# Fixed padding tiles added at the base of both sides of the SBUF allocation

A Trainium2 kernel in Tile, reviewed for correctness before it was run.

## The reference

~~~python
import jax, jax.numpy as jnp
from jax import lax
import numpy as np
D_MODEL = 1024
BATCH = 1
SEQ = 2048
DEPTH = 1
N_MIXERS = 4
HEAD_DIM = 64
FOX_HEADS = D_MODEL // HEAD_DIM
SB_HEADS = D_MODEL // HEAD_DIM
Q_BLOCK = 128
GM_CHUNK = 128
GM_WIDTH = D_MODEL
GM_GROUPS = 8
GM_GROUP_DIM = GM_WIDTH // GM_GROUPS
CONV_WIDTH = 31
FFN_HIDDEN = -(-8 * D_MODEL // (3 * 256)) * 256
DN_ALPHA = (2.0 * DEPTH) ** 0.25
DN_BETA = (8.0 * DEPTH) ** -0.25
N_GM = (DEPTH + 3) // N_MIXERS
N_FOX = (DEPTH + 2) // N_MIXERS
N_SB = (DEPTH + 1) // N_MIXERS
N_CV = DEPTH // N_MIXERS
LN_EPS = 1e-5
NEG_INF = -1e30
kernel_name = "hybrid_interleaved_gmlp_fox_stickbreak_conformer"
def _layer_norm(x, g, b):
    xf = x.astype(jnp.float32)
    mu = jnp.mean(xf, axis=-1, keepdims=True)
    xc = xf - mu
    var = jnp.mean(xc * xc, axis=-1, keepdims=True)
    return (xc * lax.rsqrt(var + LN_EPS) * g + b).astype(x.dtype)
def _gmlp_mixer(h, w_in, b_in, ln_g, ln_b, w_s, b_s, w_out):
    B, S, _ = h.shape
    z = jax.nn.gelu(h @ w_in + b_in, approximate=False)
    u, v = jnp.split(z, 2, axis=-1)
    v = _layer_norm(v, ln_g, ln_b)
    nc = S // GM_CHUNK
    v5 = v.reshape(B, nc, GM_CHUNK, GM_GROUPS, GM_GROUP_DIM)
    causal = jnp.tril(jnp.ones((GM_CHUNK, GM_CHUNK), dtype=w_s.dtype))
    w_m = w_s * causal
    sv = jnp.einsum('gts,bnsgc->bntgc', w_m, v5) + b_s.T[None, None, :, :, None]
    y = u * sv.reshape(B, S, GM_WIDTH)
    return y @ w_out
def _fox_mixer(h, w_in, b_f, w_out):
    B, S, D = h.shape
    H = FOX_HEADS
    scale = HEAD_DIM ** -0.5
    proj = h @ w_in
    q, k, v, f_logit = jnp.split(proj, [D, 2 * D, 3 * D], axis=-1)
    to_heads = lambda t: t.reshape(B, S, H, HEAD_DIM).transpose(0, 2, 1, 3)
    q, k, v = to_heads(q), to_heads(k), to_heads(v)
    log_f = jax.nn.log_sigmoid((f_logit + b_f).astype(jnp.float32))
    F = jnp.cumsum(log_f, axis=1).transpose(0, 2, 1)
    nb = S // Q_BLOCK
    kpos = jnp.arange(S)
    qb = q.reshape(B, H, nb, Q_BLOCK, HEAD_DIM).transpose(2, 0, 1, 3, 4)
    Fb = F.reshape(B, H, nb, Q_BLOCK).transpose(2, 0, 1, 3)
    pb = kpos.reshape(nb, Q_BLOCK)
    def block(args):
        q_blk, F_blk, q_pos = args
        s = jnp.einsum('bhqd,bhkd->bhqk', q_blk, k).astype(jnp.float32) * scale
        s = s + F_blk[..., None] - F[:, :, None, :]
        s = jnp.where(kpos[None, :] <= q_pos[:, None], s, NEG_INF)
        p = jax.nn.softmax(s, axis=-1).astype(v.dtype)
        return jnp.einsum('bhqk,bhkd->bhqd', p, v)
    o = lax.map(block, (qb, Fb, pb))
    o = o.transpose(1, 0, 3, 2, 4).reshape(B, S, D)
    return o @ w_out
def _stick_breaking_mixer(h, w_in, w_out):
    B, S, D = h.shape
    H = SB_HEADS
    scale = HEAD_DIM ** -0.5
    q, k, v = jnp.split(h @ w_in, 3, axis=-1)
    to_heads = lambda t: t.reshape(B, S, H, HEAD_DIM).transpose(0, 2, 1, 3)
    q, k, v = to_heads(q), to_heads(k), to_heads(v)
    nb = S // Q_BLOCK
    kpos = jnp.arange(S)
    qb = q.reshape(B, H, nb, Q_BLOCK, HEAD_DIM).transpose(2, 0, 1, 3, 4)
    pb = kpos.reshape(nb, Q_BLOCK)
    def block(args):
        q_blk, q_pos = args
        z = jnp.einsum('bhqd,bhkd->bhqk', q_blk, k).astype(jnp.float32) * scale
        mask = kpos[None, :] < q_pos[:, None]
        log_beta = jax.nn.log_sigmoid(z)
        log_1m = jnp.where(mask, jax.nn.log_sigmoid(-z), 0.0)
        rest = lax.cumsum(log_1m, axis=3, reverse=True) - log_1m
        a = jnp.where(mask, jnp.exp(log_beta + rest), 0.0).astype(v.dtype)
        return jnp.einsum('bhqk,bhkd->bhqd', a, v)
    o = lax.map(block, (qb, pb))
    o = o.transpose(1, 0, 3, 2, 4).reshape(B, S, D)
    return o @ w_out
def _conformer_conv_mixer(h, w_in, b_in, dw, dw_b, ln_g, ln_b, w_out, b_out):
    D = h.shape[-1]
    a, g = jnp.split(h @ w_in + b_in, 2, axis=-1)
    y = a * jax.nn.sigmoid(g)
    y = lax.conv_general_dilated(
        y, dw[:, None, :], window_strides=(1,), padding=[(CONV_WIDTH - 1, 0)],
        dimension_numbers=('NWC', 'WIO', 'NWC'), feature_group_count=D) + dw_b
    y = jax.nn.silu(_layer_norm(y, ln_g, ln_b))
    return y @ w_out + b_out
def _swiglu(h, w_in, w_out):
    g, u = jnp.split(h @ w_in, 2, axis=-1)
    return (jax.nn.silu(g) * u) @ w_out
def setup_inputs(seed: int = 0) -> dict:
    key = jax.random.key(seed)
    ks = iter(jax.random.split(key, 40))
    D = D_MODEL
    f32 = jnp.float32
    nrm = lambda shape, s: jax.random.normal(next(ks), shape, f32) * s
    gain = lambda shape: 1.0 + nrm(shape, 0.02)
    return {
        "x": nrm((BATCH, SEQ, D), 1.0),
        "c": nrm((BATCH, D), 1.0),
        "mod_w": nrm((DEPTH, D, 6 * D), 0.1 * D ** -0.5),
        "mod_b": nrm((DEPTH, 6 * D), 0.01),
        "ln1_g": gain((DEPTH, D)),
        "ln1_b": nrm((DEPTH, D), 0.02),
        "ln2_g": gain((DEPTH, D)),
        "ln2_b": nrm((DEPTH, D), 0.02),
        "ffn_w_in": nrm((DEPTH, D, 2 * FFN_HIDDEN), D ** -0.5),
        "ffn_w_out": nrm((DEPTH, FFN_HIDDEN, D), FFN_HIDDEN ** -0.5 * DN_BETA),
        "gm_w_in": nrm((N_GM, D, 2 * GM_WIDTH), D ** -0.5),
        "gm_b_in": nrm((N_GM, 2 * GM_WIDTH), 0.02),
        "gm_ln_g": gain((N_GM, GM_WIDTH)),
        "gm_ln_b": nrm((N_GM, GM_WIDTH), 0.02),
        "gm_w_s": nrm((N_GM, GM_GROUPS, GM_CHUNK, GM_CHUNK), 0.5 * GM_CHUNK ** -0.5),
        "gm_b_s": gain((N_GM, GM_GROUPS, GM_CHUNK)),
        "gm_w_out": nrm((N_GM, GM_WIDTH, D), GM_WIDTH ** -0.5 * DN_BETA),
        "fox_w_in": nrm((N_FOX, D, 3 * D + FOX_HEADS), D ** -0.5),
        "fox_b_f": jax.random.uniform(next(ks), (N_FOX, FOX_HEADS), f32, 1.0, 4.0),
        "fox_w_out": nrm((N_FOX, D, D), D ** -0.5 * DN_BETA),
        "sb_w_in": nrm((N_SB, D, 3 * D), D ** -0.5),
        "sb_w_out": nrm((N_SB, D, D), D ** -0.5 * DN_BETA),
        "cv_w_in": nrm((N_CV, D, 2 * D), D ** -0.5),
        "cv_b_in": nrm((N_CV, 2 * D), 0.02),
        "cv_dw": nrm((N_CV, CONV_WIDTH, D), CONV_WIDTH ** -0.5),
        "cv_dw_b": nrm((N_CV, D), 0.02),
        "cv_ln_g": gain((N_CV, D)),
        "cv_ln_b": nrm((N_CV, D), 0.02),
        "cv_w_out": nrm((N_CV, D, D), D ** -0.5 * DN_BETA),
        "cv_b_out": nrm((N_CV, D), 0.02),
    }
def reference(x, c, mod_w, mod_b, ln1_g, ln1_b, ln2_g, ln2_b, ffn_w_in, ffn_w_out,
              gm_w_in, gm_b_in, gm_ln_g, gm_ln_b, gm_w_s, gm_b_s, gm_w_out,
              fox_w_in, fox_b_f, fox_w_out,
              sb_w_in, sb_w_out,
              cv_w_in, cv_b_in, cv_dw, cv_dw_b, cv_ln_g, cv_ln_b, cv_w_out, cv_b_out):
    c_act = jax.nn.silu(c)
    for l in range(DEPTH):
        m, j = l % N_MIXERS, l // N_MIXERS
        mod = c_act @ mod_w[l] + mod_b[l]
        sh1, sc1, g1, sh2, sc2, g2 = [t[:, None, :] for t in jnp.split(mod, 6, axis=-1)]
        h = x * (1.0 + sc1) + sh1
        if m == 0:
            y = _gmlp_mixer(h, gm_w_in[j], gm_b_in[j], gm_ln_g[j], gm_ln_b[j],
                            gm_w_s[j], gm_b_s[j], gm_w_out[j])
        elif m == 1:
            y = _fox_mixer(h, fox_w_in[j], fox_b_f[j], fox_w_out[j])
        elif m == 2:
            y = _stick_breaking_mixer(h, sb_w_in[j], sb_w_out[j])
        else:
            y = _conformer_conv_mixer(h, cv_w_in[j], cv_b_in[j], cv_dw[j], cv_dw_b[j],
                                      cv_ln_g[j], cv_ln_b[j], cv_w_out[j], cv_b_out[j])
        x = _layer_norm(DN_ALPHA * x + (1.0 + g1) * y, ln1_g[l], ln1_b[l])
        h = x * (1.0 + sc2) + sh2
        y = _swiglu(h, ffn_w_in[l], ffn_w_out[l])
        x = _layer_norm(DN_ALPHA * x + (1.0 + g2) * y, ln2_g[l], ln2_b[l])
    return x
_first_inputs = setup_inputs
def setup_inputs(seed=0):
    import zlib
    import numpy as np
    out = dict(_first_inputs(seed))
    spreads = {}
    factors = {'mod_b': 6.272,
     'ln1_g': 2.766,
     'ln2_g': 7.476,
     'ln2_b': 7.857,
     'gm_b_in': 7.957,
     'gm_ln_g': 60.575,
     'gm_ln_b': 59.057,
     'gm_b_s': 22.36,
     'ln1_b': 6.089}
    for name, (base, spread) in spreads.items():
        noise = np.random.default_rng([zlib.crc32(name.encode()), seed]).standard_normal(out[name].shape)
        drawn = base * np.exp(spread * noise) if base else spread * noise
        out[name] = __import__('jax').numpy.asarray(drawn.astype(out[name].dtype))
    for name, factor in factors.items():
        out[name] = (out[name] * factor).astype(out[name].dtype)
    return out
_narrow_inputs = setup_inputs
def setup_inputs(seed=0):
    out = dict(_narrow_inputs(seed))
    wider = {'ln2_g': 3.07, 'ln2_b': 3.07, 'gm_ln_g': 4.04, 'gm_ln_b': 4.01, 'gm_b_s': 3.67}
    for name, times in wider.items():
        mean = out[name].mean()
        out[name] = (mean + times * (out[name] - mean)).astype(out[name].dtype)
    return out
_drawn_inputs = setup_inputs
def setup_inputs(seed=0):
    import zlib
    import numpy as np
    out = dict(_drawn_inputs(seed))
    spreads = {}
    factors = {}
    for name, (base, spread) in spreads.items():
        noise = np.random.default_rng([zlib.crc32(name.encode()), seed]).standard_normal(out[name].shape)
        drawn = base * np.exp(spread * noise) if base else spread * noise
        out[name] = __import__('jax').numpy.asarray(drawn.astype(out[name].dtype))
    for name, factor in factors.items():
        out[name] = (out[name] * factor).astype(out[name].dtype)
    return out
~~~

## The kernel before

This version passed the check below.

~~~python
from contextlib import ExitStack
import concourse.bass as bass
import concourse.tile as tile
from concourse import mybir
from concourse.masks import make_identity
from concourse._compat import with_exitstack
F32 = mybir.dt.float32
F32R = mybir.dt.float32r
AF = mybir.ActivationFunctionType
ALU = mybir.AluOpType
P = 128
D = 1024
S = 2048
TB = 512
NB = S // TB
NT = TB // P
ND = D // P
NK = ND // 2
NP = 11
ALPHA = 2.0 ** 0.25
EPS = 1e-5
A_OF = {1: "A11", 2: "A12", 3: "S4", 4: "A22", 5: "S1", 6: "S2", 7: "S3"}
A_AT = {n: i for i, n in enumerate(("A11", "A12", "A22", "S1", "S2", "S3", "S4"))}
@with_exitstack
def gmlp_swiglu_layer(
    ctx: ExitStack,
    tc: tile.TileContext,
    x, xT, c, modwT, modb,
    wv, wu, wo, wf, wd,
    ws, bs, cols, bv, lnb, ln1g, ln1b, ln2g, ln2b,
    out,
):
    nc = tc.nc
    const = ctx.enter_context(tc.tile_pool(name="const", bufs=1))
    small = ctx.enter_context(tc.tile_pool(name="small", bufs=4))
    psum = ctx.enter_context(tc.tile_pool(name="psum", bufs=8, space=bass.MemoryType.PSUM))
    dram = ctx.enter_context(tc.tile_pool(name="dram", bufs=1, space=bass.MemoryType.DRAM))
    ROW, HALF, UNIT = ([P, D], F32), ([P, 512], F32), ([P, 2, 512], F32R)
    cur, n = {}, [0]
    def phase(side, **tags):
        st = ExitStack()
        for tag, (bufs, kind) in tags.items():
            n[0] += 1
            p = st.enter_context(tc.tile_pool(name=f"{tag}{n[0]}", bufs=bufs, side=side, reuse_waits="tile"))
            cur[tag] = (p, kind)
        return st
    def new(tag, name, kind=None):
        p, (shape, dt) = cur[tag][0], kind or cur[tag][1]
        return p.tile(shape, dt, tag=tag, name=name)
    lo, hi = slice(0, 512), slice(512, 1024)
    def add(o, a, b):
        nc.vector.tensor_tensor(out=o, in0=a, in1=b, op=ALU.add)
    def sub(o, a, b):
        nc.gpsimd.tensor_tensor(out=o, in0=a, in1=b, op=ALU.subtract)
    def bank(name):
        return psum.tile([P, 512], F32, tag="ps", name=name)
    def parts(src, name, tag):
        o = new(tag, name, UNIT)
        nc.scalar.copy(out=o[:, 0, :], in_=src)
        nc.vector.tensor_tensor(out=o[:, 1, :], in0=src, in1=o[:, 0, :].bitcast(F32), op=ALU.subtract)
        return o
    def load_w(src, name, tag="raw"):
        r = new(tag, f"{name}_raw")
        nc.sync.dma_start(out=r, in_=src)
        return [parts(r[:, h * 512 : (h + 1) * 512], f"{name}_{h}", "w") for h in range(2)]
    HL = ((0, 0), (0, 1), (1, 0))
    ident = const.tile([P, P], F32, name="ident")
    make_identity(nc, ident)
    ones = const.tile([P, P], F32, name="ones")
    nc.vector.memset(ones, 1.0)
    mhalf = const.tile([P, 1], F32, name="mhalf")
    nc.gpsimd.memset(mhalf, -0.5)
    modc = const.tile([P, 48], F32, name="modc")
    modbc = const.tile([P, 48], F32, name="modbc")
    nc.gpsimd.dma_start(out=modbc, in_=modb)
    colc = const.tile([P, 2 * ND], F32, name="colc")
    nc.gpsimd.dma_start(out=colc, in_=cols)
    def mod_col(k, d, plus, tag="late"):
        j = k * ND + d
        w = new(tag, f"modw{j}")
        nc.sync.dma_start(out=w, in_=modwT[j])
        nc.vector.scalar_tensor_tensor(
            out=w, in0=w, scalar=1.0, in1=env["cact"], op0=ALU.mult, op1=ALU.mult,
            accum_out=modc[:, j : j + 1],
        )
        nc.vector.tensor_scalar(
            modc[:, j : j + 1], modc[:, j : j + 1], modbc[:, j : j + 1], plus, ALU.add, ALU.add
        )
        return modc[:, j : j + 1]
    def mod_of(to, k, d, plus, tag="late"):
        def make():
            to[d] = mod_col(k, d, plus, tag)
        return make
    def bcast(vec, name, tag="late"):
        t = new(tag, name)
        nc.sync.dma_start(out=t, in_=vec.partition_broadcast(P))
        return t
    def spread(k, name):
        line = dram.tile([ND, P], F32, name=f"{name}_line")
        nc.sync.dma_start(out=line.rearrange("d p -> p d"), in_=modc[:, k * ND : (k + 1) * ND])
        t = new("late", name)
        nc.sync.dma_start(out=t, in_=line.rearrange("d p -> (d p)").partition_broadcast(P))
        return t
    def bn(r, st, q):
        nc.vector.bn_stats(out=st[:, q, :], in_=r[:, q * 512 : (q + 1) * 512])
    def norm_of(st, name):
        mv = small.tile([P, 2], F32, tag="mv", name=f"{name}_mv")
        nc.vector.bn_aggr(out=mv, in_=st)
        ve = small.tile([P, 1], F32, tag="ve", name=f"{name}_ve")
        nc.vector.tensor_scalar(ve, mv[:, 1:2], EPS, None, ALU.add)
        rs = small.tile([P, 1], F32, tag="rs", name=f"{name}_rs")
        nc.gpsimd.tensor_tensor(out=rs, in0=ve, in1=mhalf, op=ALU.pow)
        nw = small.tile([P, 1], F32, tag="nw", name=f"{name}_nw")
        nc.vector.scalar_tensor_tensor(out=nw, in0=rs, scalar=ve, in1=rs, op0=ALU.mult, op1=ALU.mult)
        nc.vector.tensor_scalar(nw, nw, -0.5, 1.5, ALU.mult, ALU.add)
        nc.vector.tensor_tensor(out=rs, in0=rs, in1=nw, op=ALU.mult)
        return mv[:, 0:1], rs
    def normalise(r, st, name):
        mu, rs = norm_of(st, name)
        nm = small.tile([P, 1], F32, tag="nm", name=f"{name}_nm")
        nc.vector.scalar_tensor_tensor(out=nm, in0=mu, scalar=-1.0, in1=rs, op0=ALU.mult, op1=ALU.mult)
        nc.scalar.activation(r, r, AF.Identity, bias=nm, scale=rs)
    def stats_tile(name, groups=2):
        return small.tile([P, groups, 6], F32, tag=f"st{groups}", name=f"{name}_st", bufs=20 if groups == 2 else 1)
    def ahead(makers, depth=2):
        made = [m() for m in makers[:depth]]
        def results():
            for i in range(len(makers)):
                if i + depth < len(makers):
                    made.append(makers[i + depth]())
                yield made[i]
        return results()
    def token_major(operands, nk, name, between=()):
        ps = [[bank(f"{name}_ps{t}{h}") for h in range(2)] for t in range(NT)]
        for k, (a, w) in enumerate(operands):
            for t in range(NT):
                for part, wpart in HL:
                    for h in range(2):
                        nc.tensor.matmul(
                            ps[t][h],
                            lhsT=a[:, part, t * P : (t + 1) * P],
                            rhs=w[h][:, wpart, :],
                            start=(k == 0 and part == 0 and wpart == 0),
                            stop=(k == nk - 1 and part == 1),
                        )
            for f in between[k :: nk]:
                f()
        return ps
    def feature_major(w, rhs, name):
        ps = bank(name)
        n = 0
        for d in range(ND):
            for wpart, part in HL:
                nc.tensor.matmul(
                    ps,
                    lhsT=w[d // 4][:, wpart, (d % 4) * P : (d % 4 + 1) * P],
                    rhs=rhs[d][:, part, :],
                    start=(n == 0),
                    stop=(n == 3 * ND - 1),
                )
                n += 1
        return ps
    x1d = [dram.tile([TB, D], F32, name=f"x1d{b}") for b in range(NB)]
    hop = [[[dram.tile([P, TB], F32, name=f"hop{o}_{k}_{sb}") for sb in range(2)] for k in range(NK)] for o in range(7)]
    aop = [[[dram.tile([P, TB], F32, name=f"aop{o}_{k}_{sb}") for sb in range(2)] for k in range(NP)] for o in range(7)]
    def start():
        cact = new("cact", "cact")
        nc.sync.dma_start(out=cact, in_=c.partition_broadcast(P))
        nc.scalar.activation(cact, cact, AF.Silu)
        env["cact"] = cact
    sh1, sc1, g1, sh2, sc2, g2 = ([None] * ND for _ in range(6))
    env = {}
    def setup_spatial():
        wm = new("bcv", "wm")
        nc.sync.dma_start(out=wm, in_=ws)
        wm3 = wm.rearrange("s (g t) -> s g t", t=P)
        nc.gpsimd.affine_select(
            out=wm3, in_=wm3,
            pattern=[[0, 8], [1, P]], compare_op=ALU.is_ge, fill=0.0, base=0, channel_multiplier=-1,
        )
        lb = new("raw", "lnb_bc")
        nc.sync.dma_start(out=lb, in_=lnb.partition_broadcast(P))
        bsr = new("raw", "bs_row")
        nc.sync.dma_start(out=bsr[0:1, :], in_=bs)
        tb = new("bcv", "tb")
        for q in range(2):
            ps = bank(f"tb_ps{q}")
            for i in range(4):
                g = 4 * q + i
                sl = slice(g * P, (g + 1) * P)
                nc.tensor.matmul(ps[:, i * P : (i + 1) * P], lhsT=lb[:, sl], rhs=wm[:, sl], start=True, stop=False)
                nc.tensor.matmul(ps[:, i * P : (i + 1) * P], lhsT=ones[0:1, :], rhs=bsr[0:1, sl], start=False, stop=True)
            nc.scalar.copy(out=tb[:, q * 512 : (q + 1) * 512], in_=ps)
        env["wm"], env["tb"] = wm, tb
    def v_operands(b, hT):
        def operands(d):
            if b == 0:
                sh1[d] = mod_col(0, d, 0.0, "first")
                sc1[d] = mod_col(1, d, 1.0, "first")
            r = new("xh" if b else "first", f"xT{b}_{d}", HALF)
            nc.sync.dma_start(out=r, in_=xT[d, :, b * TB : (b + 1) * TB])
            nc.vector.tensor_scalar(r, r, sc1[d], sh1[d], ALU.mult, ALU.add)
            hT.append(parts(r, f"hT{b}_{d}", "hT"))
            return hT[d], load_w(wv[d * P : (d + 1) * P, :], f"wv{b}_{d}", "raw" if b else "first")
        return ahead([lambda d=d: operands(d) for d in range(ND)])
    def v_part(b, operands, between):
        ps = token_major(operands, ND, f"v{b}", between)
        if b == 0:
            env["first"].close()
            env["mix"] = phase("left", yT=(8, UNIT), raw=(3, ROW), bcv=(3, ROW), vrow=(4, ROW))
            env["bv"] = bcast(bv, "bv_bc", "bcv")
        vh = [new("vrow", f"v{b}_{t}") for t in range(NT)]
        for t in range(NT):
            for h in range(2):
                sl = slice(h * 512, (h + 1) * 512)
                nc.vector.tensor_tensor(out=vh[t][:, sl], in0=ps[t][h], in1=env["bv"][:, sl], op=ALU.add)
            nc.scalar.activation(vh[t], vh[t], AF.Gelu)
        def norm(t):
            st = stats_tile(f"lnv{b}_{t}")
            for q in range(2):
                bn(vh[t], st, q)
            normalise(vh[t], st, f"lnv{b}_{t}")
        return vh, norm
    def us_part(b, hT, vh, norm, between, mods):
        u = [None] * ND
        yT = [None] * ND
        weights = ahead([lambda i=i: load_w(wu[i], f"wu{b}_{i}") for i in range(ND)], 1)
        if b == 0:
            setup_spatial()
        def u_tile(i):
            w = next(weights)
            p = feature_major(w, hT, f"u{b}_{i}_ps")
            u[i] = new("u", f"u{b}_{i}")
            nc.scalar.activation(u[i], p, AF.Gelu, bias=colc[:, i : i + 1])
        def s_tile(i):
            p = bank(f"s{b}_{i}_ps")
            ts_ = slice(i * P, (i + 1) * P)
            for t in range(NT):
                nc.tensor.matmul(
                    p[:, t * P : (t + 1) * P], lhsT=vh[t][:, ts_], rhs=env["wm"][:, ts_],
                    start=True, stop=True,
                )
            sv = new("sv", f"sv{b}_{i}")
            nc.vector.scalar_tensor_tensor(
                out=sv.rearrange("c (n t) -> c n t", t=P),
                in0=p.rearrange("c (n t) -> c n t", t=P),
                scalar=colc[:, ND + i : ND + i + 1],
                in1=env["tb"][:, ts_].unsqueeze(1).broadcast_to([P, NT, P]),
                op0=ALU.mult, op1=ALU.add,
            )
            nc.vector.tensor_tensor(out=sv, in0=sv, in1=u[i], op=ALU.mult)
            yT[i] = parts(sv, f"yT{b}_{i}", "yT")
        for i, step in enumerate("u0 n0 u1 n1 u2 n2 n3 u3 h u4 s0 s1 u5 s2 s3 u6 s4 s5 s6 u7 s7".split()):
            if i < len(mods):
                mods[i]()
            if step == "h":
                between()
            else:
                {"u": u_tile, "n": norm, "s": s_tile}[step[0]](int(step[1]))
        return yT
    def y_part(b, yT, following, between):
        operands = ahead([lambda i=i: (yT[i], load_w(wo[i * P : (i + 1) * P, :], f"wo{b}_{i}")) for i in range(ND)])
        ps = token_major(operands, ND, f"y{b}", between)
        following()
        rows = [new("late", f"r{b}_{t}") for t in range(NT)]
        last = b == NB - 1
        for r, p in zip(rows, ps):
            for q, sl in enumerate((lo, hi)):
                if last:
                    nc.vector.tensor_tensor(out=r[:, sl], in0=p[q], in1=env["g1"][:, sl], op=ALU.mult)
                else:
                    nc.scalar.copy(out=r[:, sl], in_=p[q])
        def norm(t):
            r = rows[t]
            xt = new("h3" if last else "late", f"x{b}_{t}")
            row = b * TB + t * P
            nc.sync.dma_start(out=xt, in_=x[row : row + P, :])
            if not last:
                nc.vector.tensor_tensor(out=r, in0=r, in1=env["g1"], op=ALU.mult)
            nc.vector.scalar_tensor_tensor(out=r, in0=xt, scalar=ALPHA, in1=r, op0=ALU.mult, op1=ALU.add)
            st = stats_tile(f"ln1_{b}_{t}")
            for q in range(2):
                bn(r, st, q)
            normalise(r, st, f"ln1_{b}_{t}")
            nc.gpsimd.tensor_tensor(out=r, in0=r, in1=env["ln1g"], op=ALU.mult)
            e = nc.vector if last else nc.gpsimd
            e.tensor_tensor(out=r, in0=r, in1=env["ln1b"], op=ALU.add)
            nc.sync.dma_start(out=x1d[b][t * P : (t + 1) * P, :], in_=r)
        return rows, norm
    def h2_part(b, i, cols_of, tag):
        sb = b // 2
        def store(n, src):
            nc.sync.dma_start(out=hop[A_AT[n]][i][sb], in_=src)
        pair = new(tag, f"h2_{b}_{i}", ROW)
        h = [pair[:, lo], pair[:, hi]]
        for q, r in enumerate(h):
            d = i + q * NK
            p = bank(f"h2T{b}_{d}_ps")
            for t in range(NT):
                nc.tensor.transpose(p[:, t * P : (t + 1) * P], cols_of(t, q), ident)
            nc.scalar.activation(r, p, AF.Identity, bias=sh2[d], scale=sc2[d])
        if b % 2 == 0:
            store("A11", h[0])
            store("A12", h[1])
        else:
            pair = new(tag, f"h2a1_{b}_{i}", ROW)
            for q, n in enumerate(("A11", "A12")):
                nc.sync.dma_start(out=pair[:, q * 512 : (q + 1) * 512], in_=hop[A_AT[n]][i][sb])
            a11, a12, a21, a22 = pair[:, lo], pair[:, hi], *h
            store("A22", a22)
            nc.gpsimd.tensor_tensor(out=a22, in0=a21, in1=a22, op=ALU.add)
            sub(a21, a11, a21)
            sub(a11, a22, a11)
            sub(a12, a12, a11)
            for n, src in (("S1", a22), ("S2", a11), ("S3", a21), ("S4", a12)):
                store(n, src)
    def a_operands(r0, r1, name):
        a11, a21, a12, a22 = r0[0], r0[1], r1[0], r1[1]
        s = [new("s", f"{name}_s{i}") for i in range(4)]
        nc.gpsimd.tensor_tensor(out=s[0], in0=a21, in1=a22, op=ALU.add)
        nc.gpsimd.tensor_tensor(out=s[2], in0=a11, in1=a21, op=ALU.subtract)
        nc.gpsimd.tensor_tensor(out=s[1], in0=s[0], in1=a11, op=ALU.subtract)
        nc.gpsimd.tensor_tensor(out=s[3], in0=a12, in1=s[1], op=ALU.subtract)
        return {"A11": a11, "A12": a12, "A22": a22, "S1": s[0], "S2": s[1], "S3": s[2], "S4": s[3]}
    def load_ops(sb, names):
        def tag_of(n, k):
            return "late" if n in ("A22", "S3") or (n == "S4" and k > 1) else "ops" + n
        out = {}
        for n in names:
            out[n] = []
            for k in range(NK):
                t = new("h3" if sb else "s" if n in ("S3", "A22") else "hr", f"h2{n}r_{sb}_{k}", HALF)
                nc.sync.dma_start(out=t, in_=hop[A_AT[n]][k][sb])
                out[n].append(parts(t, f"h2{n}_{sb}_{k}", tag_of(n, k)))
        return out
    def ffn_in(sb, ops, between={}):
        def product(ps, w, a, first):
            for k in range(NK):
                for wpart, part in HL:
                    nc.tensor.matmul(
                        ps, lhsT=w[:, wpart, k * P : (k + 1) * P], rhs=a[k][:, part, :],
                        start=(first and k == 0 and wpart == 0 and part == 0),
                        stop=(k == NK - 1 and wpart == 1),
                        skip_group_check=True,
                    )
        B = {}
        def weight(fp, pr, gu):
            nm = f"f{sb}_{fp}{'gu'[gu]}"
            if pr == 1:
                b1, b2 = new("raw2", f"{nm}_b1"), new("raw2", f"{nm}_b2")
                nc.sync.dma_start(out=b1, in_=wf[fp, gu, :, :D])
                nc.sync.dma_start(out=b2, in_=wf[fp, gu, :, D:])
                B[gu] = b1[:, lo], b1[:, hi], b2[:, lo], b2[:, hi]
            b11, b12, b21, b22 = B[gu]
            if pr == 5:
                sub(b11, b12, b11)
            elif pr == 6:
                sub(b11, b22, b11)
            elif pr == 7:
                sub(b12, b22, b12)
            elif pr == 4:
                sub(b21, b21, b11)
            return parts({2: b21, 3: b22, 4: b21, 7: b12}.get(pr, b11), f"{nm}_w{pr}", "w")
        order = (1, 2, 5, 6, 7, 4, 3)
        weights = ahead([
            lambda fp=fp, pr=pr, gu=gu: weight(fp, pr, gu) for fp in range(NP) for pr in order for gu in range(2)
        ], 4)
        for fp in range(NP):
            X, Y, Z, c1, u1, u2 = {}, {}, {}, {}, {}, {}
            for pr in order:
                for gu in range(2):
                    nm = f"f{sb}_{fp}{'gu'[gu]}"
                    w = next(weights)
                    a = ops[A_OF[pr]]
                    if pr == 1:
                        X[gu] = bank(f"{nm}_X")
                        product(X[gu], w, a, True)
                        c1[gu] = new("c", f"{nm}_c1")
                        nc.scalar.copy(out=c1[gu], in_=X[gu])
                    elif pr == 2:
                        Y[gu] = bank(f"{nm}_Y")
                        product(Y[gu], w, a, True)
                        nc.vector.tensor_tensor(out=c1[gu], in0=Y[gu], in1=c1[gu], op=ALU.add)
                    elif pr == 6:
                        product(X[gu], w, a, False)
                        u1[gu] = new("c", f"{nm}_u1")
                        nc.scalar.copy(out=u1[gu], in_=X[gu])
                    elif pr == 5:
                        Z[gu] = bank(f"{nm}_Z")
                        product(Z[gu], w, a, True)
                    elif pr == 7:
                        product(X[gu], w, a, False)
                        u2[gu] = new("c", f"{nm}_u2")
                        nc.scalar.copy(out=u2[gu], in_=X[gu])
                        nc.vector.tensor_tensor(out=u2[gu], in0=Z[gu], in1=u2[gu], op=ALU.add)
                    elif pr == 4:
                        product(X[gu], w, a, False)
                    elif pr == 3:
                        product(Z[gu], w, a, False)
                        nc.vector.tensor_tensor(out=u1[gu], in0=Z[gu], in1=u1[gu], op=ALU.add)
                if (fp, pr) in between:
                    between[fp, pr]()
            for cc in (c1, u2, u1):
                nc.scalar.activation(cc[0], cc[0], AF.Silu)
                nc.vector.tensor_tensor(out=cc[0], in0=cc[0], in1=cc[1], op=ALU.mult)
            a21 = new("c", f"a21_{sb}_{fp}")
            nc.scalar.activation(a21, X[0], AF.Silu)
            nc.vector.tensor_tensor(out=a21, in0=X[1], in1=a21, op=ALU.mult)
            for n, src in a_operands((c1[0], a21), (u1[0], u2[0]), f"aop{sb}_{fp}").items():
                nc.sync.dma_start(out=aop[A_AT[n]][fp][sb], in_=src)
    def residual(b, t, r, cs, st, scaled=False):
        xt = new("xr", f"xr{b}_{t}_{cs.start}")[:, : cs.stop - cs.start]
        nc.sync.dma_start(out=xt, in_=x1d[b][t * P : (t + 1) * P, cs])
        if not scaled:
            nc.gpsimd.tensor_tensor(out=r[:, cs], in0=r[:, cs], in1=env["g2"][:, cs], op=ALU.mult)
        nc.vector.scalar_tensor_tensor(out=r[:, cs], in0=xt, scalar=ALPHA, in1=r[:, cs], op0=ALU.mult, op1=ALU.add)
        if (b, t) == (NB - 1, NT - 1):
            for c in range(cs.start, cs.stop, 256):
                nc.vector.bn_stats(out=st[:, c // 256, :], in_=r[:, c : c + 256])
        else:
            bn(r, st, cs.start // 512)
    def finish(b, t, r, st, e):
        row = b * TB + t * P
        if e is None:
            mu, rs = norm_of(st, f"ln2_{b}_{t}")
            for cs in (lo, hi):
                nc.vector.scalar_tensor_tensor(
                    out=r[:, cs], in0=r[:, cs], scalar=mu, in1=env["ln2g"][:, cs], op0=ALU.subtract, op1=ALU.mult
                )
                nc.vector.scalar_tensor_tensor(
                    out=r[:, cs], in0=r[:, cs], scalar=rs, in1=env["ln2b"][:, cs], op0=ALU.mult, op1=ALU.add
                )
                nc.sync.dma_start(out=out[row : row + P, cs], in_=r[:, cs])
        else:
            normalise(r, st, f"ln2_{b}_{t}")
            nc.gpsimd.tensor_tensor(out=r, in0=r, in1=env["ln2g"], op=ALU.mult)
            e.tensor_tensor(out=r, in0=r, in1=env["ln2b"], op=ALU.add)
            nc.sync.dma_start(out=out[row : row + P, :], in_=r)
    prs = [(sb, p) for sb in range(2) for p in range(NT)]
    chain = [None] * NP
    def right(pr, k, tag="w"):
        nm = f"wd{pr}_{k}"
        def load(q, cs):
            t = new("ld", f"{nm}_{q}{cs.start}")
            nc.sync.dma_start(out=t, in_=wd[(2 * k + q) * P : (2 * k + q + 1) * P, cs])
            return t
        if pr == 1:
            t = load(0, lo)
        elif pr == 2:
            t = load(1, lo)
        elif pr == 5:
            t = chain[k] = new("chain", f"chain{k}")
            b11 = load(0, lo)
            sub(t, load(0, hi), b11)
        elif pr == 6:
            t = chain[k]
            sub(t, load(1, hi), t)
        elif pr == 3:
            t = load(1, hi)
        elif pr == 7:
            t = load(1, hi)
            sub(t, t, load(0, hi))
        else:
            t = chain[k]
            sub(t, load(1, lo), t)
        return parts(t, f"{nm}_w", tag)
    def left(pr, k, sb, tag="w", ld="ld"):
        t = new(ld, f"al{pr}_{k}{sb}")
        nc.sync.dma_start(out=t, in_=aop[A_AT[A_OF[pr]]][k][sb])
        return parts(t, f"alw{pr}_{k}{sb}", tag)
    def mm(ps, a, w, p, k, first, cs=slice(0, 512)):
        for part, wpart in HL:
            nc.tensor.matmul(
                ps[:, cs], lhsT=a[:, part, p * P : (p + 1) * P], rhs=w[:, wpart, cs],
                start=(first and part == 0 and wpart == 0), stop=(k == NP - 1 and part == 1),
                skip_group_check=True,
            )
    def ffn_out():
        both = phase("left", acc1=(8, ROW), chain=(NP, HALF), late=(3, ROW), xr=(4, HALF), w2=(5, UNIT), ld2=(3, HALF))
        over = phase("left", acc0=(8, ROW))
        r1 = [new("acc1", f"o1_{sb}{p}") for sb, p in prs]
        r0 = [new("acc0", f"o0_{sb}{p}") for sb, p in prs]
        st0 = [stats_tile(f"ln2_{2 * sb}_{p}") for sb, p in prs]
        st1 = [stats_tile(f"ln2_{2 * sb + 1}_{p}", 4 if (sb, p) == prs[-1] else 2) for sb, p in prs]
        def operands(pr, k):
            return right(pr, k, "fin" if pr == 4 else "w"), [left(pr, k, sb, ("w", "w2")[sb], ("ld", "ld2")[sb]) for sb in range(1 if pr == 4 else 2)]
        def evacuate(pr, i, ps):
            c11, c12, c21, c22 = r0[i][:, lo], r0[i][:, hi], r1[i][:, lo], r1[i][:, hi]
            to = {2: c11, 5: c22, 3: c12, 1: c11, 6: c12, 7: c22}
            if pr in (2, 5, 3):
                nc.scalar.copy(out=to[pr], in_=ps)
            elif pr != 4:
                add(to[pr], ps, to[pr])
            else:
                nc.vector.tensor_tensor(out=c21, in0=ps, in1=env["g2"][:, lo], op=ALU.mult)
        def finishing(pr, i):
            sb, p = prs[i]
            if pr == 6:
                residual(2 * sb, p, r0[i], lo, st0[i])
            elif pr == 7:
                residual(2 * sb, p, r0[i], hi, st0[i])
                finish(2 * sb, p, r0[i], st0[i], nc.vector)
            elif pr == 4:
                residual(2 * sb + 1, p, r1[i], hi, st1[i])
        steps = [(pr, k) for pr in (2, 5, 3, 1, 6, 7, 4) for k in range(NP)]
        wl = []
        for (pr, k), (w, a) in zip(steps, ahead([lambda pr=pr, k=k: operands(pr, k) for pr, k in steps], 3)):
            on = prs[:NT] if pr == 4 else prs
            if pr == 4:
                wl.append(w)
            if k == 0 and pr in (2, 5, 1):
                ps = [bank(f"o{pr}_{i}") for i in range(8)]
            for i, (sb, p) in enumerate(on):
                mm(ps[i], a[sb], w, p, k, first=(k == 0 and pr in (2, 5, 1)))
            if pr == 5 and k == 0:
                env["g2"] = spread(5, "g2_bc")
                env["ln2g"] = bcast(ln2g, "ln2g_bc")
                env["ln2b"] = bcast(ln2b, "ln2b_bc")
            if k < 8:
                finishing(pr, k)
            if pr == 7 and k == 7:
                over.close()
                over = phase("left", fin=(NP, UNIT))
            if k == NP - 1:
                if pr == 4:
                    al = [left(4, k, 1, *(("w2", "ld2") if k < 5 else ("w", "ld"))) for k in range(NP)]
                for i in range(len(on)):
                    evacuate(pr, i, ps[i])
        for p in range(NT):
            residual(1, p, r1[p], lo, st1[p], True)
            finish(1, p, r1[p], st1[p], nc.vector)
        for p in range(NT):
            i = NT + p
            for cs in (lo,) if p < NT - 1 else (slice(0, 256), slice(256, 512)):
                for k in range(NP):
                    mm(ps[i], al[k], wl[k], p, k, first=False, cs=cs)
                nc.vector.tensor_tensor(out=r1[i][:, cs], in0=ps[i][:, cs], in1=env["g2"][:, cs], op=ALU.mult)
                residual(3, p, r1[i], cs, st1[i], True)
            finish(3, p, r1[i], st1[i], [nc.vector, nc.gpsimd, None, None][p])
        over.close()
        both.close()
    late = phase("left", late=(12, ROW))
    mix = phase("left", w=(7, UNIT), cact=(1, ROW))
    env["first"] = phase("left", first=(17, ROW))
    early = phase("right", hT=(8, UNIT), u=(5, HALF), xh=(2, HALF), sv=(2, HALF))
    start()
    hT = []
    operands = v_operands(0, hT)
    rows, norm = None, None
    for b in range(NB):
        before = [lambda t=t: norm(t) for t in range(NT)] if rows else []
        if b == 1:
            before += [mod_of(sc2, 4, d, 1.0) for d in range(ND)]
        vh, vnorm = v_part(b, operands, before)
        def between():
            if rows:
                for i in range(NK):
                    h2_part(b - 1, i, lambda t, q: rows[t][:, (i + q * NK) * P : (i + q * NK + 1) * P], "late")
        mods = []
        if b == 0:
            mods = [mod_of(g1, 2, d, 1.0, "vrow") for d in range(ND)]
        elif b == 2:
            mods = [mod_of(g2, 5, d, 1.0) for d in range(ND)]
        yT = us_part(b, hT, vh, vnorm, between, mods)
        hT, ops, nxt = [], {}, []
        def following():
            if b < NB - 1:
                nxt.append(v_operands(b + 1, hT))
            else:
                ops.update(load_ops(0, ("A11", "A12")))
        if b == NB - 1:
            early.close()
            first = phase("right", opsA11=(4, UNIT), opsA12=(4, UNIT), raw2=(4, ROW), hr=(2, HALF))
        before = []
        if b == 0:
            env["g1"] = spread(2, "g1_bc")
            env["ln1g"] = bcast(ln1g, "ln1g_bc")
            env["ln1b"] = bcast(ln1b, "ln1b_bc")
            before = [mod_of(sh2, 3, d, 0.0) for d in range(ND)]
        rows, norm = y_part(b, yT, following, before)
        operands = nxt and nxt[0]
    env["mix"].close()
    mix.close()
    rest = phase(
        "left", s=(4, HALF), opsS4=(2, UNIT), opsS2=(4, UNIT), h3=(4, ROW), c=(8, HALF), w=(6, UNIT), opsS1=(4, UNIT),
    )
    def tail(i):
        x1 = new("h3", f"x1c_{i}", ([P, NT, 2, P], F32))
        src = x1d[NB - 1].rearrange("(t p) (q k d) -> p t q k d", p=P, q=2, d=P)
        for t in range(NT):
            nc.sync.dma_start(out=x1[:, t], in_=src[:, t, :, i, :])
        h2_part(NB - 1, i, lambda t, q: x1[:, t, q, :], "h3")
    ops.update(load_ops(0, ("S1", "S2")))
    between = {(i + 2, 1): lambda i=i: tail(i) for i in range(NK)}
    between[0, 1] = lambda: (ops.update(load_ops(0, ("S3", "A22"))), norm(0), norm(1))
    between[0, 2] = lambda: (norm(2), norm(3), ops.update(load_ops(0, ("S4",))))
    ffn_in(0, ops, between)
    ops = load_ops(1, ("A11", "A12", "S1", "S2", "S3", "A22", "S4"))
    ffn_in(1, ops)
    first.close()
    rest.close()
    late.close()
    most = phase("right", ld=(9, HALF), w=(10, UNIT))
    ffn_out()
    most.close()
def kernel(**inputs):
    import numpy as np
    import concourse.bacc as bacc
    from concourse.bass_utils import run_bass_kernel_spmd
    f = {k: np.asarray(v) for k, v in inputs.items()}
    x = f["x"][0]
    w_in = f["gm_w_in"][0]
    cols = lambda v: v.reshape(ND, P).T
    wf = f["ffn_w_in"][0].reshape(2, NK, P, 2, NP, 2, P).transpose(4, 3, 2, 0, 5, 1, 6)
    arrays = {
        "x": x,
        "xT": x.T.reshape(ND, P, S),
        "c": f["c"][0],
        "modwT": f["mod_w"][0].T.reshape(48, P, D),
        "modb": f["mod_b"][0].reshape(48, P).T,
        "wv": w_in[:, D:],
        "wu": w_in[:, :D].reshape(ND, P, ND, P).transpose(2, 1, 0, 3).reshape(ND, P, D),
        "wo": f["gm_w_out"][0],
        "wf": wf.reshape(NP, 2, P, 2 * D),
        "wd": f["ffn_w_out"][0],
        "ws": f["gm_w_s"][0].transpose(2, 0, 1).reshape(P, D),
        "bs": f["gm_b_s"][0].reshape(1, D),
        "cols": np.concatenate([cols(f["gm_b_in"][0, :D]), cols(f["gm_ln_g"][0])], axis=1),
        "bv": f["gm_b_in"][0, D:],
        "lnb": f["gm_ln_b"][0],
        "ln1g": f["ln1_g"][0],
        "ln1b": f["ln1_b"][0],
        "ln2g": f["ln2_g"][0],
        "ln2b": f["ln2_b"][0],
    }
    arrays = {f"in_{k}": np.ascontiguousarray(v) for k, v in arrays.items()}
    nc = bacc.Bacc("TRN2", target_bir_lowering=False, num_devices=1)
    args = [
        nc.dram_tensor(k, v.shape, mybir.dt.from_np(v.dtype), kind="ExternalInput").ap()
        for k, v in arrays.items()
    ]
    args.append(nc.dram_tensor("out_x", (S, D), F32, kind="ExternalOutput").ap())
    with tile.TileContext(nc, schedule_with_timeline_sim=True) as tc:
        gmlp_swiglu_layer(tc, *args)
    r = run_bass_kernel_spmd(nc, [arrays], core_ids=[0])
    return r.results[0]["out_x"].reshape(1, S, D)
~~~

## The change

The change shifts the start address of every phase pool in SBUF. A small `pad_left` pool is opened after `const` and `small`, and a `pad_right` pool is opened before any right-hand phase. The 4096-byte and 2048-byte working tiles then sit at different, presumably better aligned, offsets for the DMAs and engines. The dataflow and arithmetic are unchanged; each pad is written once with zeros and kept for the whole kernel.

~~~diff
--- before.py
+++ after.py
@@ -34,8 +34,11 @@
     const = ctx.enter_context(tc.tile_pool(name="const", bufs=1))
     small = ctx.enter_context(tc.tile_pool(name="small", bufs=4))
     psum = ctx.enter_context(tc.tile_pool(name="psum", bufs=8, space=bass.MemoryType.PSUM))
     dram = ctx.enter_context(tc.tile_pool(name="dram", bufs=1, space=bass.MemoryType.DRAM))
+    for side, pad in (("left", 448), ("right", 480)):
+        pads = ctx.enter_context(tc.tile_pool(name=f"pad_{side}", bufs=1, side=side))
+        nc.vector.memset(pads.tile([P, pad // 4], F32, name=f"pad_{side}"), 0.0)
     ROW, HALF, UNIT = ([P, D], F32), ([P, 512], F32), ([P, 2, 512], F32R)
     cur, n = {}, [0]
     def phase(side, **tags):
         st = ExitStack()
~~~

## The check

The check is the build for the chip, then a run in the instruction-level simulator with its race detector on. The run must end, and the outputs must be finite and agree with the reference within bounds. The ways it can end:

A. it passes
B. a data race: two accesses to the same memory (SBUF, PSUM or DRAM) that nothing orders, a PSUM bank conflict among them
C. a semaphore race: a wait that different increments can meet, or an increment or clear that is not ordered with a wait and can change what the wait sees
D. deadlock or hang: instructions wait on each other for ever, whether the build finds the cycle, the simulator stops, or the run times out
E. NaN or inf turns up in an output or on the way
F. wrong values: finite, but they differ from the reference by more than the check allows
G. a read of memory that was never written or still holds another tile's data, or an access out of bounds
H. the build refuses the kernel: no space, an operand or instruction that the hardware rules do not allow, or a check of the builder such as low-precision accumulation
I. the chip stops the program with an error

## The review, before the run

**SBUF space is the first risk.** The pads are never released before the end, so they add to every phase. The sizes below are bytes per partition, with slots rounded up to 32.

- `const`: `ident` 512, `ones` 512, `mhalf` 32, `modc` 192, `modbc` 192, `colc` 64. Sum 1504.
- `small`: `mv`, `ve`, `rs`, `nw`, `nm` at 4 × 32 each give 640. `st2` is 20 × 64 = 1280 and `st4` is 96. Sum 2016.
- Permanent total before the change: 3520.
- The pads add 448 + 480 = 928, so the permanent total becomes 4448.

Peak of each phase, with ROW = UNIT = 4 KiB and HALF = 2 KiB:

- Block 0, `first` open: left is late 48 + w 28 + cact 4 + first 68 = 148 KiB. Right is hT 32 + u 10 + xh 4 + sv 4 = 50 KiB. Sum 198 KiB.
- After `env["first"].close()`: left is 48 + 32 + (yT 32 + raw 12 + bcv 12 + vrow 16) = 152 KiB, right 50 KiB. Sum 202 KiB.
- Last block, after `early.close()`: `first = phase("right", opsA11=(4, UNIT), opsA12=(4, UNIT), raw2=(4, ROW), hr=(2, HALF))` is 52 KiB. `late`, `mix` and `env["mix"]` are still open on the left at 152 KiB. Sum **204 KiB**.
- `rest`: s 8 + opsS4 8 + opsS2 16 + h3 16 + c 16 + w 24 + opsS1 16 = 104 KiB, plus late 48 KiB and right 52 KiB. Sum **204 KiB** again.
- `ffn_out`: left 100 + fin 44 = 144 KiB, right ld 18 + w 40 = 58 KiB. Sum 202 KiB.

The Trainium skill's SBUF page gives 224 KiB active minus 16 KiB of DMA-descriptor scratch, about 208 KiB (212992 bytes) usable. The old peak is 208896 + 3520 = 212416, which leaves 576 bytes. The new peak is 208896 + 4448 = 213344, which is 352 bytes over. Anything the builder reserves for itself makes this worse.

One pad alone might fit; both do not, because left and right stacks share the same gap. The `rest` phase has no unused tag to absorb the difference. The first place to run out is the right-hand phase opened at `b == NB - 1`. The change passes only if the allocator's real limit is at least 352 bytes above the 208 KiB figure.

**Other places checked.**

- Pool order is safe. `pad_right` is opened before `early`, `first` and `most`, and `ctx` closes it after them. `pad_left` lies above `small` and below `late`. Each side stays a stack.
- Tile naming is safe. The inline `pads.tile(..., name=...)` has no variable to name it, but the `dram.tile` calls in list comprehensions already use that form.
- Shapes and dtype are safe. 448 / 4 = 112 and 480 / 4 = 120 fp32 columns, on 128 partitions, in SBUF.
- Races: each pad has one writer, the Vector memset, and no reader. Its slot is never shared, so nothing needs ordering against it.
- Semaphores: there are no manual increments or waits, and Tile generates them all. Two extra Vector instructions at the start add no cross-engine cycle.
- PSUM is untouched: eight banks under tag `ps`, with the same order of first writes. The interleaved `X`/`Z` groups keep their `start` flags.
- Slot counts per tag are unchanged, so no new slot deadlock arises.
- Uninitialised reads: no new reader exists, and the pads are fully written.
- Numerics: no operand or operation changes, and uniform address shifts that are multiples of 32 keep fp32 alignment.

**Least trust:** `(("left", 448), ("right", 480))` against the 576 bytes left in the two 204 KiB phases.

Chances: A 0.23, B 0.01, C 0.01, D 0.02, E 0.005, F 0.01, G 0.01, H 0.70, I 0.005.

Forecast: H.

## The result

The version was refused by the build.

~~~text
ValueError: Not enough space for pool "hr16" with 4 kb per partition, max_allocated=0 in MemoryType.SB. There was 3.5 kb per partition left
  Pool allocated at kernel.py:47
  line 647, in kernel: gmlp_swiglu_layer(tc, *args)
~~~

## The repair

A later version passed the same check. Against the failing version:

~~~diff
--- before.py
+++ after.py
@@ -637,7 +637,7 @@
         "ln2b": f["ln2_b"][0],
     }
     arrays = {f"in_{k}": np.ascontiguousarray(v) for k, v in arrays.items()}
-    nc = bacc.Bacc("TRN2", target_bir_lowering=False, num_devices=1)
+    nc = bacc.Bacc("TRN2", target_bir_lowering=False, num_devices=1, dynamic_dma_scratch_size=4096)
     args = [
         nc.dram_tensor(k, v.shape, mybir.dt.from_np(v.dtype), kind="ExternalInput").ap()
         for k, v in arrays.items()
~~~

## Why

The added loop `for side, pad in (("left", 448), ("right", 480)):` opens two pools through `ctx`, so they stay open until the kernel function ends. Together they take 928 bytes per partition out of the gap that the left and right pool stacks share. That gap was almost fully used already.

The tool names pool "hr16". `phase` numbers pools with `n[0]`, in the order in which they are opened:

- `late` is 1.
- `w` and `cact` are 2 and 3.
- `first` is 4.
- `hT`, `u`, `xh` and `sv` are 5 to 8.
- `yT`, `raw`, `bcv` and `vrow` are 9 to 12.
- `opsA11`, `opsA12`, `raw2` and `hr` are 13 to 16.

So "hr16" is the last pool of `first = phase("right", opsA11=(4, UNIT), opsA12=(4, UNIT), raw2=(4, ROW), hr=(2, HALF))`, opened under `b == NB - 1`. It asks for two HALF slots, 2 × 2048 bytes, which is the "4 kb" of the message.

At that point the left side holds late 48, w 28, cact 4, yT 32, raw 12, bcv 12 and vrow 16, which is 152 KiB. The right side holds 48 KiB, because `early` has been closed. That makes 204800 bytes. Against 208 KiB (212992 bytes), 8192 bytes remain. The tiles of `const` and `small` take 3520 and the pads 928, leaving 3744 by this count.

The tool reports "3.5 kb". If that figure is exact, it is 3584 bytes, or 512 short of 4096. Without the pads it would be 4512, which fits with 416 to spare. That agrees with the earlier version passing. The 928 bytes turn a small surplus into a shortage.

The pools opened just before `hr` fitted, so this request is the first to fail. The later `rest` phase reaches the same 204 KiB. The build stopped before it, so a failure there was not run.

The repair changes one line, the `bacc.Bacc` call, by adding `dynamic_dma_scratch_size=4096`. The pads and all pool sizes stay as they were, and the later version passed. The line therefore enlarges the space that tile pools may use. The Trainium skill's SBUF page gives 16 KiB per partition as the DMA-descriptor scratch. If the argument is bytes per partition and that was the default, about 12 KiB is freed, far more than the shortage.

This cures the shortage and does not silence the check, since the pools now have real room. The scratch serves descriptors written for DMAs issued from GpSimd. In the printed kernel those are only the loads of `modbc` and `colc`, and every other DMA uses `nc.sync`. A smaller scratch is therefore plausible here, and the run in the simulator passed with it.

Removing the two pads would also restore the earlier allocation, which passed.

Three things are not settled. The units and default of `dynamic_dma_scratch_size` are not printed. The roughly 160 bytes between 3744 and 3584 may be rounding or an allocation outside the printed code. Nor does any run show whether one pad alone would have fitted.

## On a chip

The build refused the kernel, so no program exists to do harm on a chip. The shortage is measured against the SBUF left after the DMA scratch, as the skill's SBUF page describes it; the repaired build placed the same pools and pads once the scratch was set smaller. No hardware run is shown.

## The review in hindsight

The review was right, and the deciding step was to add up every open pool on both sides, phase by phase: "The new peak is 208896 + 4448 = 213344, which is 352 bytes over." It also named the place, "the right-hand phase opened at `b == NB - 1`", and "hr16" is the last pool of that phase.

One detail is weaker than it reads. The review put the old margin at 576 bytes and concluded "One pad alone might fit". If the printed 3.5 kb is exact, the old margin was 416 bytes. Both 448 and 480 exceed that, so neither pad alone would have fitted. The count covered only tiles visible in the code. Its remark that anything the builder reserves "makes this worse" leaned the right way, but was not carried into that sentence.

## What to carry to other kernels

When a change adds even a small allocation that lives for the whole kernel, add it to the peak of every phase, on both sides of the SBUF stack, and compare with about 208 KiB on trn2 rather than 224. A kernel that fits with a few hundred bytes to spare cannot take alignment padding for free. When the DMAs issued from the Pool queue need few descriptors, a smaller descriptor scratch can make the room, as the repair here did, but count those descriptors first, since too many for the scratch can hang a chip; treat a margin counted from visible tiles as an upper bound.
